# A change to a kernel

A Trainium2 kernel in Tile. Each change is traced through the code before it is run; then its result is given, and at the end why.

## The inputs

From the reference program:

~~~python
D_MODEL = 1024
BATCH = 1
SEQ = 512
DEPTH = 1
MLA_HEADS = 8
MLA_Q_RANK = 384
MLA_KV_RANK = 256
MLA_NOPE_DIM = 64
MLA_ROPE_DIM = 32
MLA_V_DIM = 64
MLA_QK_DIM = MLA_NOPE_DIM + MLA_ROPE_DIM
FOX_HEADS = 8
FOX_HEAD_DIM = 64
FOX_WIDTH = FOX_HEADS * FOX_HEAD_DIM
MIX_WIDTH = MLA_HEADS * MLA_V_DIM + FOX_WIDTH
ROPE_THETA = 10000.0
BLOCK_Q = 128
IN_SPLITS = (MLA_Q_RANK, MLA_KV_RANK, MLA_ROPE_DIM, FOX_WIDTH, FOX_WIDTH, FOX_WIDTH, FOX_HEADS)
IN_WIDTH = sum(IN_SPLITS)
PEER_HEADS = 8
N_KEYS = 128
N_EXPERTS = N_KEYS * N_KEYS
PEER_QDIM = 256
PEER_HALF = PEER_QDIM // 2
PEER_TOPK = 16
PEER_CHUNK = 64
EPS = 1e-6
kernel_name = "hybrid_mla_fox_peer_adaln_layer"
_drawn_inputs = setup_inputs
def setup_inputs(seed: int = 0) -> dict:
    key = jax.random.key(seed)
    ks = jax.random.split(key, 24)
    f32 = jnp.float32
    D = D_MODEL
    def nrm(k, shape, scale):
        return jax.random.normal(k, shape, f32) * scale
    def gain(k, n):
        return 1.0 + 0.02 * jax.random.normal(k, (n,), f32)
    x = jax.random.normal(ks[0], (BATCH, SEQ, D), f32)
    c = jax.random.normal(ks[1], (BATCH, D), f32)
    offset = jax.random.randint(ks[2], (BATCH, 1), 0, 1024, dtype=jnp.int32)
    positions = (offset + jnp.arange(SEQ, dtype=jnp.int32)[None, :]).astype(jnp.int32)
    return {
        "x": x,
        "c": c,
        "positions": positions,
        "w_ada": nrm(ks[3], (D, 6 * D), 0.5 * D ** -0.5),
        "b_ada": nrm(ks[4], (6 * D,), 0.01),
        "norm1_g": gain(ks[5], D),
        "w_in": nrm(ks[6], (D, IN_WIDTH), D ** -0.5),
        "mla_qa_g": gain(ks[7], MLA_Q_RANK),
        "mla_kva_g": gain(ks[8], MLA_KV_RANK),
        "w_uq": nrm(ks[9], (MLA_Q_RANK, MLA_HEADS * MLA_QK_DIM), MLA_Q_RANK ** -0.5),
        "w_ukv": nrm(ks[10], (MLA_KV_RANK, MLA_HEADS * (MLA_NOPE_DIM + MLA_V_DIM)), MLA_KV_RANK ** -0.5),
        "mla_q_g": gain(ks[11], MLA_QK_DIM),
        "mla_k_g": gain(ks[12], MLA_QK_DIM),
        "fox_q_g": gain(ks[13], FOX_HEAD_DIM),
        "fox_k_g": gain(ks[14], FOX_HEAD_DIM),
        "b_f": 2.0 + 0.5 * jax.random.normal(ks[15], (FOX_HEADS,), f32),
        "w_o": nrm(ks[16], (MIX_WIDTH, D), MIX_WIDTH ** -0.5),
        "norm2_g": gain(ks[17], D),
        "w_pq": nrm(ks[18], (D, PEER_HEADS * PEER_QDIM), D ** -0.5),
        "sub_keys": nrm(ks[19], (PEER_HEADS, 2, N_KEYS, PEER_HALF), PEER_HALF ** -0.5),
        "peer_u": nrm(ks[20], (N_EXPERTS, D), D ** -0.5),
        "peer_v": nrm(ks[21], (N_EXPERTS, D), PEER_HEADS ** -0.5),
    }
def setup_inputs(seed=0):
    import zlib
    import numpy as np
    out = dict(_drawn_inputs(seed))
    spreads = {}
    factors = {'b_ada': 5.929,
     'norm1_g': 8.0,
     'mla_qa_g': 8.0,
     'mla_kva_g': 8.0,
     'mla_q_g': 8.0,
     'mla_k_g': 8.0,
     'fox_q_g': 8.0,
     'fox_k_g': 8.0,
     'b_f': 4.512,
     'norm2_g': 6.703}
    for name, (base, spread) in spreads.items():
        noise = np.random.default_rng([zlib.crc32(name.encode()), seed]).standard_normal(out[name].shape)
        drawn = base * np.exp(spread * noise) if base else spread * noise
        out[name] = __import__('jax').numpy.asarray(drawn.astype(out[name].dtype))
    for name, factor in factors.items():
        out[name] = (out[name] * factor).astype(out[name].dtype)
    return out
~~~

## The kernel

This version passes the check below. Parts that the changes do not touch are left out, as marked.

~~~python
import math
from contextlib import ExitStack, nullcontext
import numpy as np
import concourse.bass as bass
import concourse.bacc as bacc
import concourse.tile as tile
from concourse import mybir
from concourse.bass_utils import run_bass_kernel_spmd
F32 = mybir.dt.float32
F32R = mybir.dt.float32r
F16 = mybir.dt.float16
I32 = mybir.dt.int32
U16 = mybir.dt.uint16
AF = mybir.ActivationFunctionType
OP = mybir.AluOpType
AX = mybir.AxisListType
PSUM = bass.MemoryType.PSUM
P = 128
S = 512
D = 1024
KD = D // P
NT = S // P
H = 8
QR, KVR, ND, RD, VD = 384, 256, 64, 32, 64
QK = ND + RD
FD = 64
EPS = 1e-6
NK = 128
TOPK = 16
NE = NK * NK
PAIRS = [(a, b) for a in range(TOPK) for b in range(TOPK) if (a + 1) * (b + 1) <= TOPK]
NP = len(PAIRS)
BIG = 1e30
SPARSE = 3
DENSE = [0, 1, 2]
ND_T = len(DENSE) * P
GT = 16
NG = ND_T // GT
GI = 8
GSCALE = 4096.0
OT = 8
EARLY = 15
AHEAD = 20
def pair_runs():
    runs, col, a = [], 0, 0
    while a < TOPK:
        nb = TOPK // (a + 1)
        a2 = a
        while a2 < TOPK and TOPK // (a2 + 1) == nb:
            a2 += 1
        runs.append((col, a, a2 - a, nb))
        col += (a2 - a) * nb
        a = a2
    return runs
def pipe(tasks, lag=1):
    live, tasks, n = [], iter(tasks), 0
    while True:
        t = next(tasks, None)
        if t is not None:
            live.append((n, t))
        elif not live:
            return
        for s, g in reversed(live):
            if (n - s) % lag == 0 and next(g, live) is live:
                live = [x for x in live if x[1] is not g]
        n += 1
        yield
class Layer:
    def __init__(self, ctx, tc, I, out):
        self.tc, self.nc, self.I, self.out = tc, tc.nc, I, out
        pool = lambda name, bufs=1, **k: ctx.enter_context(tc.tile_pool(name=name, bufs=bufs, **k))
        self.cp = pool("cp")
        self.g8p = pool("g8", 2)
        self.k3p = pool("k3", 6)
        self.k2p = pool("k2", 7)
        self.wk = pool("wk", 2)
        self.ps = pool("ps", 6, space=PSUM)
        self.ps2 = pool("ps2", 2, space=PSUM)
        self.dr = pool("dr", 1, space=bass.MemoryType.DRAM)
        self.ohp = pool("oh", 4)
        self.top = ctx.enter_context(ExitStack())
        self.k4p = self.top.enter_context(tc.tile_pool(name="k4", bufs=12))
        self.q4p = self.top.enter_context(tc.tile_pool(name="q4", bufs=8))
        self.w4p = self.top.enter_context(tc.tile_pool(name="w4", bufs=4))
        self.l4p = self.top.enter_context(tc.tile_pool(name="l4", bufs=4))
    def bank(self, shape=(P, 512), name="bank"):
        return self.ps.tile(list(shape), F32, name=name, tag="bank")
    def bank2(self):
        return self.ps2.tile([P, 512], F32, name="bank2", tag="bank2")
    def k4(self, shape, name, dt=F32):
        return self.k4p.tile(list(shape), dt, name=name, tag="k4")
    def q4(self, shape, name, dt=F32):
        return self.q4p.tile(list(shape), dt, name=name, tag="q4")
    def k3(self, shape, name, dt=F32):
        return self.k3p.tile(list(shape), dt, name=name, tag="k3")
    def k2(self, shape, name, dt=F32):
        return self.k2p.tile(list(shape), dt, name=name, tag="k2")
    def g8(self, shape, name):
        return self.g8p.tile(list(shape), F32, name=name, tag="g")
    def oh(self, shape, name, dt=F32):
        return self.ohp.tile(list(shape), dt, name=name, tag="oh")
    def o4(self, shape, name):
        return self.oh(shape, name, F32)
    def dn(self, shape, name, dt=F32, bufs=1):
        return self.dp.tile(list(shape), dt, name=name, tag=name, bufs=bufs)
    def w4(self, shape, name, dt=F32):
        return self.w4p.tile(list(shape), dt, name=name, tag="w4")
    def l4(self, shape, name, dt=F32):
        return self.l4p.tile(list(shape), dt, name=name, tag="l4")
    def w8(self, shape, name):
        return self.dn(shape, "w8", F32, 4)
    def sm(self, shape, name, dt=F32, bufs=None):
        return self.wk.tile(list(shape), dt, name=name, tag=name, **({"bufs": bufs} if bufs else {}))
    def rsqrt(self, out, ss, n, inv):
        g = self.nc.gpsimd
        t = self.sm([P, 16], "rst", bufs=4)[:, :n]
        g.tensor_scalar(t, ss, inv, EPS, op0=OP.mult, op1=OP.add)
        g.tensor_tensor(out=out, in0=t, in1=self.mhalf[:, :n], op=OP.pow)
    def transposes(self, srcs, evac, rows=P):
        for j0 in range(0, len(srcs), 4):
            n = min(4, len(srcs) - j0)
            pb = self.bank()
            for j in range(n):
                self.nc.tensor.transpose(pb[:rows, j * P:(j + 1) * P], srcs[j0 + j], self.ident)
            evac(j0, n, pb[:rows, :n * P].rearrange("p (n t) -> p n t", n=n))
    def ecopy(self, dst, src, i=0):
        if i % 2:
            self.nc.vector.tensor_copy(dst, src)
        else:
            self.nc.scalar.copy(dst, src)
    def into(self, dst, i=0):
        return lambda j, n, p: self.ecopy(dst[:, j:j + n, :], p, i + j // 4)
    def apart(self, dst, k0):
        def f(j, n, p):
            hi, lo = (t[:, k0 + j:k0 + j + n, :] for t in dst)
            self.nc.scalar.copy(hi, p)
            self.nc.vector.tensor_tensor(out=lo, in0=p, in1=hi, op=OP.subtract)
        return f
    def scaled(self, dst, a, b=None):
        def f(j, n, p):
            for q in range(n):
                d, s, x = dst(j + q), p[:, q, :], j + q
                if x % 2:
                    if b is None:
                        self.nc.vector.tensor_scalar(d, s, a[:, x:x + 1], None, op0=OP.mult)
                    else:
                        self.nc.vector.tensor_scalar(d, s, a[:, x:x + 1], b[:, x:x + 1], op0=OP.mult, op1=OP.add)
                else:
                    self.nc.scalar.activation(d, s, AF.Identity, scale=a[:, x:x + 1],
                                              bias=0.0 if b is None else b[:, x:x + 1])
        return f
    def mm(self, pb, lhs, rhs, kd):
        for k in range(kd):
            self.nc.tensor.matmul(pb, lhs(k), rhs(k), start=(k == 0), stop=(k == kd - 1))
    def setup(self):
        nc, cp, I = self.nc, self.cp, self.I
        v = nc.vector
        self.csb = cp.tile([P, KD], F32, name="csb")
        nc.sync.dma_start(self.csb, I["c"])
        self.cols = cp.tile([P, 6 * KD], F32, name="cols")
        nc.scalar.dma_start(self.cols, I["cols"])
        nc.scalar.activation(self.csb, self.csb, AF.Silu)
        self.x = [None] * NT
        self.wt = {}
        self.mods, self.last_load = {}, None
        self.mhalf = cp.tile([P, 16], F32, name="mhalf")
        v.memset(self.mhalf, -0.5)
        jp = self.k4([P, P], "jp")
        nc.gpsimd.iota(jp, pattern=[[1, P]], base=0, channel_multiplier=-1, allow_small_or_imprecise_dtypes=True)
        self.ident = cp.tile([P, P], F32, name="ident")
        v.tensor_scalar(self.ident, jp, 0.0, None, op0=OP.is_equal)
        self.tri = cp.tile([P, P], F32, name="tri")
        v.tensor_scalar(self.tri, jp, 0.0, None, op0=OP.is_ge)
        self.ones = cp.tile([P, P], F32, name="ones")
        v.memset(self.ones, 1.0)
        self.mask = cp.tile([P, S], F32, name="mask")
        v.memset(self.mask, 0.0)
        v.tensor_scalar(self.mask[:, S - P:], jp, 0.0, BIG, op0=OP.is_gt, op1=OP.mult)
    def tables(self):
        nc, cp, I = self.nc, self.cp, self.I
        v = nc.vector
        self.io = cp.tile([P, P], F32, name="io")
        nc.gpsimd.iota(self.io, pattern=[[1, P]], base=0, channel_multiplier=0, allow_small_or_imprecise_dtypes=True)
        self.io16 = cp.tile([P, NK, OT], F16, name="io16")
        v.tensor_copy(self.io16, self.io[:, :, None].to_broadcast([P, NK, OT]))
        self.qcol_a = cp.tile([QK, 1], F32, name="qcol_a")
        self.qcol_b = cp.tile([FD + 2, 1], F32, name="qcol_b")
        g = cp.tile([ND, 4], F32, name="gcols")
# ... lines 189 to 196 left out
        self.latg = cp.tile([P, 5], F32, name="latg")
        nc.scalar.dma_start(self.latg, I["lat_g"])
        self.bf = cp.tile([P, H], F32, name="bf")
        nc.scalar.dma_start(self.bf, I["b_f"].to_broadcast([P, H]))
        self.logf = [cp.tile([P, H], F32, name=f"logf{i}") for i in range(NT)]
        self.rope_tables()
    def rope_tables(self):
# ... lines 204 to 207 left out
        pos = cp.tile([P, NT], I32, name="pos")
        nc.scalar.dma_start(pos, I["pos"])
        frq = cp.tile([P, hf], F32, name="frq")
# ... lines 211 to 213 left out
        posf = cp.tile([P, NT], F32, name="posf")
# ... lines 215 to 237 left out
        for j, name in enumerate("qk"):
            g1 = rg[:, j * RD:j * RD + hf][:, None, :].to_broadcast([P, NT, hf])
            g2 = rg[:, j * RD + hf:(j + 1) * RD][:, None, :].to_broadcast([P, NT, hf])
            c = cp.tile([P, NT, RD], F32, name="rc_" + name)
            s = cp.tile([P, NT, RD], F32, name="rs_" + name)
            v.tensor_tensor(out=c[:, :, :hf], in0=cs, in1=g1, op=OP.mult)
            v.tensor_tensor(out=c[:, :, hf:], in0=cs, in1=g2, op=OP.mult)
            v.scalar_tensor_tensor(out=s[:, :, :hf], in0=sn, scalar=-1.0, in1=g2, op0=OP.mult, op1=OP.mult)
            v.tensor_tensor(out=s[:, :, hf:], in0=sn, in1=g1, op=OP.mult)
            self.rope[name] = (c, s)
    def load(self, out, in_):
        self.nc.sync.dma_start(out, in_)
    def wload(self, src, alloc):
        kd, n = src.shape[1:]
        step = max(1, (4 if alloc == self.g8 else 2) * 512 // n)
        parts = []
        for k in range(0, kd, step):
            w = alloc([P, min(step, kd - k), n], "w")
            with self.tc.issue_after(self.last_load.ins) if alloc == self.g8 else nullcontext():
                t = self.nc.sync.dma_start(w, src[:, k:min(kd, k + step), :])
            if alloc != self.g8:
                self.last_load = t
            parts.append(w)
        return lambda k: parts[k // step][:, k % step, :]
    def mod_sums(self, w, n=KD):
        v = self.nc.vector
        acc = self.k3([P, 512], "macc")
        v.tensor_scalar(acc, w(0), self.csb[:, 0:1], None, op0=OP.mult)
        for k in range(1, n):
            v.scalar_tensor_tensor(out=acc, in0=w(k), scalar=self.csb[:, k:k + 1], in1=acc, op0=OP.mult, op1=OP.add)
        return acc
    def mod_cols(self, j, name, bias, gain=None, n=KD, halves=(0, 1)):
        nc = self.nc
        t = self.mods[name]
        for half in halves:
            w = self.wload(self.I["w_ada"][j, half], self.g8 if n == KD else self.q4 if half == 0 else self.oh if gain is None else self.l4)
            acc = self.mod_sums(w, n)
            yield
            pb = self.bank2()
            cs = slice(half * 4, half * 4 + 4)
            for q in range(4):
                qs = slice(q * P, (q + 1) * P)
                for k in range(n, KD):
                    nc.tensor.matmul(pb[:, q:q + 1], w(k)[:, qs], self.csb[:, k:k + 1], start=(k == n), stop=False)
                nc.tensor.matmul(pb[:, q:q + 1], acc[:, qs], self.ones[:, 0:1], start=(n == KD), stop=True)
            nc.vector.tensor_tensor(out=t[:, cs], in0=pb[:, :4], in1=self.cols[:, bias * KD:][:, cs], op=OP.add)
            if gain is not None:
                nc.vector.scalar_tensor_tensor(out=t[:, cs], in0=t[:, cs], scalar=1.0,
                                               in1=self.cols[:, gain * KD:][:, cs], op0=OP.add, op1=OP.mult)
    def mod_row(self, j, name, row, new, alloc):
        nc = self.nc
        t = self.mods[name] = new([P, D], name)
        for half in range(2):
            c = slice(half * 512, (half + 1) * 512)
            b = self.k3([P, 512], name + "b")
            acc = self.mod_sums(self.wload(self.I["w_ada"][j, half], alloc))
            self.load(b, self.I["rows"][row:row + 1, c].to_broadcast([P, 512]))
            yield
            pb = self.bank2()
            nc.tensor.matmul(pb, self.ones, acc, start=True, stop=True)
            nc.vector.tensor_tensor(out=t[:, c], in0=pb, in1=b, op=OP.add)
    def normed_T(self, dst, x, a, b):
        nc = self.nc
        h = self.k4([P, D], "xn")
        ss, rstd = self.sm([P, 1], "nss"), self.sm([P, 1], "nrs")
        nc.scalar.activation(h, x, AF.Square, accum_out=ss)
        self.rsqrt(rstd, ss, 1, 1.0 / D)
        nc.vector.tensor_scalar(h, x, rstd, None, op0=OP.mult)
        yield
        self.transposes([h[:, k * P:(k + 1) * P] for k in range(KD)], self.scaled(dst, a, b))
    def weights(self, i, name, alloc):
        if (i // 2, name) not in self.wt:
            self.wt[i // 2, name] = self.wload(self.I[name], alloc)
        return self.wt[i // 2, name]
    def halves(self, i, name, src, engs, new=None):
        if (i // 2, name) not in self.wt:
            kd, n = src.shape[1:]
            his, los = [], []
            for k in range(0, kd, 2):
# ... lines 317 to 319 left out
                self.nc.scalar.copy(hi, w)
                engs[k // 2 % len(engs)].tensor_tensor(out=lo, in0=w, in1=hi, op=OP.subtract)
                his += [hi[:, x, :] for x in range(2)]
                los += [lo[:, x, :] for x in range(2)]
            self.wt[i // 2, name] = his.__getitem__, los.__getitem__
        return self.wt[i // 2, name]
    def mm3(self, pb, lhs, rhs, kd):
        pe = self.nc.tensor
        for k in range(kd):
            (lh, ll), (rh, rl) = (tuple(f(k) for f in t) for t in (lhs, rhs))
            pe.matmul(pb, lh, rh, start=(k == 0), stop=False)
            pe.matmul(pb, lh, rl, start=False, stop=False)
            pe.matmul(pb, ll, rh, start=False, stop=(k == kd - 1))
    def w_in(self, i, name):
        v, g = self.nc.vector, self.nc.gpsimd
        new = {"w_c0": self.oh, "w_c1": self.oh, "w_fq": self.k4, "w_fv": self.oh}.get(name) if i > 1 else None
        return self.halves(i, name, self.I[name], (g, g, v) if i > 1 else (v, g), new)
    def part(self, f, hl, engs):
        for q in range(0, KD, 4):
            hi, lo, src = (t[:, q:q + 4] for t in (*hl, f))
            self.nc.scalar.copy(hi, src)
            engs[q // 4].tensor_tensor(out=lo, in0=src, in1=hi, op=OP.subtract)
    def hidden(self, i, T):
        nc = self.nc
        x = self.k4([P, D], "x")
        self.load(x, self.I["x"][i * P:(i + 1) * P, :])
        f = x.rearrange("p (k t) -> p k t", k=KD)
        yield from self.normed_T(lambda k: f[:, k, :], x, self.mods["a1"], self.mods["b1"])
        T["hT"] = [self.k4([P, KD, P], "hT" + z, F32R) for z in "hl"]
        self.part(f, T["hT"], (nc.vector, nc.gpsimd))
    def times_h(self, pb, i, T, name):
        self.mm3(pb, [lambda k, z=z: T["hT"][z][:, k, :] for z in range(2)], self.w_in(i, name), KD)
    def latent_q(self, i, T):
        nc, v = self.nc, self.nc.vector
        pq = self.bank()
        self.times_h(pq[:, :QR], i, T, "w_c0")
        T["cl"] = cl = self.k3([P, QR + KVR], "cl")
        T["ssl"] = ss = self.sm([P, 3], "ssl", bufs=NT)
        rs = self.sm([P, 1], "rslq")
        nc.scalar.activation(cl[:, :QR], pq[:, :QR], AF.Square, accum_out=ss[:, 0:1], scale=QR ** -0.5)
        self.rsqrt(rs, ss[:, 0:1], 1, 1.0)
        v.tensor_scalar(cl[:, :QR], pq[:, :QR], rs, None, op0=OP.mult)
        yield
# ... lines 363 to 380 left out
    def forget(self, i, T):
# ... lines 382 to 398 left out
        for j in range(i + 1):
            nc.tensor.matmul(pb[:, :H], self.tri if j == i else self.ones, self.logf[j],
                             start=(j == 0), stop=(j == i))
        T["fcum"] = self.sm([P, H], "fcum", bufs=NT)
        v.tensor_copy(T["fcum"], pb[:, :H])
    def mla_tile(self, i, T):
# ... lines 405 to 408 left out
        HQ = H // 2
# ... lines 410 to 427 left out
        for a in range(2):
            hs = slice(a * HQ, (a + 1) * HQ)
            v.tensor_tensor(out=qa[:, hs], in0=q3[a], in1=rs[:, 0, hs][:, :, None].to_broadcast([P, HQ, QK]), op=OP.mult)
        v.tensor_tensor(out=ka[:, :, :ND], in0=k3, in1=rs[:, 1][:, :, None].to_broadcast([P, H, ND]), op=OP.mult)
# ... lines 432 to 452 left out
    def head_transposes(self, dst, src, rows, gain):
        def ev(j, n, p):
            if gain is None:
                self.nc.vector.tensor_copy(dst[:, j:j + n, :], p)
            else:
                self.nc.scalar.activation(dst[:, j:j + n, :], p, AF.Identity, scale=gain)
        self.transposes([src[:, h, :] for h in range(H)], ev, rows)
# ... lines 460 to 476 left out
    def fox_v(self, i, T):
        pb = self.bank()
        self.times_h(pb, i, T, "w_fv")
        T["V"] = self.q4([P, 2, H, VD], "V")
        self.nc.scalar.copy(T["V"][:, 1].rearrange("p h d -> p (h d)"), pb)
        yield
    def head(self, i, T, g, h):
        nc, v = self.nc, self.nc.vector
        n = (i + 1) * P
        Q, K = (("Qa", "Ka"), ("Qb", "Kb"))[g]
        A = T[i].setdefault("att", {})
# ... lines 488 to 491 left out
        for j in range(i + 1):
            nc.tensor.matmul(ps[:, j * P:(j + 1) * P], T[i][Q][:, h, :], T[j][K][:, h, :], start=True, stop=True)
        s = self.k2([P, S], "s")
        v.tensor_tensor_reduce(out=s[:, :n], in0=ps[:, :n], in1=self.mask[:, S - n:], op0=OP.add, op1=OP.min,
# ... lines 496 to 505 left out
        for j in range(i + 1):
            nc.tensor.matmul(po[:, p0:p0 + 2 * VD], pT[:, j, :], T[j]["V"][:, g, h // 2 * 2:h // 2 * 2 + 2, :],
                             start=(j == 0), stop=(j == i))
        if h % 4 < 3:
# ... lines 510 to 524 left out
    def heads(self, i, T):
        return [self.head(i, T, g, h) for g in (1, 0) for h in range(H)]
    def w_o(self, i, half):
        return self.halves(i, f"w_o{half}", self.I["w_o"][half], (self.nc.vector, self.nc.gpsimd))
    def out_proj(self, i, T, half):
        nc = self.nc
        if half == 0:
            self.x[i] = self.k4([P, D], "x1")
            self.load(self.x[i], self.I["x"][i * P:(i + 1) * P, :])
        w = self.w_o(i, half)
        if i == 2 and half == 0:
            self.mods["g1"] = self.k4([P, D], "g1")
            self.load(self.mods["g1"], self.g1d.to_broadcast([P, D]))
        cs = slice(half * 512, (half + 1) * 512)
        pb = self.bank()
        self.mm3(pb, [lambda k, z=z: T["oT"][z][:, k, :] for z in range(2)], w, KD)
        t = self.k2([P, 512], "og")
        nc.vector.tensor_tensor(out=t, in0=pb, in1=self.mods["g1"][:, cs], op=OP.mult)
        (nc.vector if half else nc.gpsimd).tensor_tensor(out=self.x[i][:, cs], in0=self.x[i][:, cs], in1=t, op=OP.add)
        if half == 1:
            nc.scalar.dma_start(self.xd[i], self.x[i])
        yield
    def w_pq(self, i, c):
        v, g = self.nc.vector, self.nc.gpsimd
        return self.halves(i, f"w_pq{c}", self.I["w_pq"][c], (v,) if c == 0 else (v, g))
    def queries(self, group, T, c):
        nc = self.nc
        n = len(group) * P
        G = T[group[0]]
        w = self.w_pq(group[0], c)
        h = [lambda k, z=z: G["h2"][z][k // 4][:, k % 4, :] for z in range(2)]
        keys = self.k2([P, 4, NK], "keys")
        self.load(keys, self.I["keys"][c])
        qT = (self.oh([P, 4, n], "qpT", F32) if group[0] == 0 else self.k4([P, 4, n], "qpT"))
        for j in range(4):
            pb = self.bank()
            self.mm3(pb[:, :n], [lambda k, z=z: w[z](k)[:, j * P:(j + 1) * P] for z in range(2)], h, KD)
            self.ecopy(qT[:, j, :], pb[:, :n], j)
            if j == 1 and c < 3:
                self.w_pq(group[0], c + 1)
            if j < 3:
                yield
        yield
        for a in range(len(group)):
            pb = self.bank()
            for j in range(4):
                nc.tensor.matmul(pb[:, j * NK:(j + 1) * NK], qT[:, j, a * P:(a + 1) * P], keys[:, j, :],
                                 start=True, stop=True)
            i = group[a]
            sc = T[i]["sc", c] = self.k2([P, 4, NK], "sc")
            nc.scalar.copy(sc.rearrange("p a b -> p (a b)"), pb)
    def best(self, i, T, c):
        if c == 0:
            T["tv"] = self.sm([P, H, 2, TOPK], "tv", bufs=2)
            T["ti"] = self.sm([P, H, 2, TOPK], "ti", U16, bufs=2)
        for j in range(4):
            s2 = self.sm([P, NK], "sc2", bufs=1)
            h, z = 2 * c + j // 2, j % 2
            self.top16(T["sc", c][:, j, :], s2, T["tv"][:, h, z], T["ti"][:, h, z])
    def choose(self, i, T, hh):
        if hh == 0:
            T["e"] = tuple(self.cp.tile([P, H, TOPK], dt, name=x + str(i)) for x, dt in (("ids", I32), ("gate", F32)))
            self.chosen[i] = tuple(t.rearrange("p h k -> p (h k)") for t in T["e"])
        hs = slice(4 * hh, 4 * hh + 4)
        yield from self.select(T["tv"][:, hs], T["ti"][:, hs], *(t[:, hs] for t in T["e"]))
    def hidden2(self, i, group, T):
        nc = self.nc
        if i == group[0]:
            new = self.q4 if i else self.k4
            T[i]["h2"] = [[new([P, KD // 2, len(group) * P], x, F32R) for _ in range(2)] for x in ("h2hi", "h2lo")]
        ts = slice(group.index(i) * P, (group.index(i) + 1) * P)
        f = self.x[i].rearrange("p (k t) -> p k t", k=KD)
        yield from self.normed_T(lambda k: f[:, k, :], self.x[i], self.mods["a2"], self.mods["b2"])
        for q in range(2):
            (hi, lo), src = (z[q][:, :, ts] for z in T[group[0]]["h2"]), f[:, 4 * q:4 * q + 4]
            nc.scalar.copy(hi, src)
            nc.gpsimd.tensor_tensor(out=lo, in0=src, in1=hi, op=OP.subtract)
            if i in DENSE:
                for z, h in enumerate((hi, lo)):
                    nc.scalar.dma_start(self.hd[z, :, 4 * q:4 * q + 4, DENSE.index(i) * P:][:, :, :P], h.bitcast(F32))
        if i == SPARSE:
            h2 = self.k4([P, KD, P], "h2")
            self.transposes([f[:, k, :] for k in range(KD)], self.into(h2))
            nc.scalar.dma_start(self.h2d, h2)
    def dense_h2(self):
        nc = self.nc
        self.top.close()
        self.dp = self.top.enter_context(self.tc.tile_pool(name="dense", bufs=1, reuse_waits="tile"))
        self.hhi, self.hlo = ([self.dn([P, KD // 2, ND_T], x + str(q), F32R) for q in range(2)] for x in ("hhi", "hlo"))
        self.us = {0: self.u_load(0)}
        for q in range(2):
            for z, hs in enumerate((self.hhi, self.hlo)):
                nc.gpsimd.dma_start(hs[q], self.hd[z, :, 4 * q:4 * q + 4])
    def top16(self, src, scratch, vals, idx):
        v = self.nc.vector
        v.max(out=vals[:, :8], in_=src)
        v.max_index(out=idx[:, :8], in_max=vals[:, :8], in_values=src)
        v.match_replace(out=scratch, in_to_replace=vals[:, :8], in_values=src, imm_value=-3e38)
        v.max(out=vals[:, 8:], in_=scratch)
        v.max_index(out=idx[:, 8:], in_max=vals[:, 8:], in_values=scratch)
    def select(self, tv, ti, ids, gate):
        nc = self.nc
        v, g = nc.vector, nc.gpsimd
        R = 4
        t1 = self.sm([P, R, 2, TOPK], "tif")
        v.tensor_copy(t1.rearrange("p r z k -> p (r z k)"), ti.rearrange("p h z k -> p (h z k)"))
        v.tensor_scalar(t1[:, :, 0, :], t1[:, :, 0, :], float(NK), None, op0=OP.mult)
        cand, cid = self.sm([P, R, NP], "cand"), self.sm([P, R, NP], "cid")
        for eng, src, dst in ((v, tv, cand), (g, t1, cid)):
# ... lines 634 to 640 left out
        yield
        ts, tp = self.sm([P, R, TOPK], "ts"), self.sm([P, R, TOPK], "tp", U16)
        tpf, idf = self.sm([P, R, TOPK], "tpf"), self.sm([P, R, TOPK], "idf")
        c2 = self.sm([P, NP], "c2")
        for r in range(R):
            self.top16(cand[:, r], c2, ts[:, r], tp[:, r])
        v.tensor_copy(tpf, tp)
        yield
        gs, tg = self.sm([P, R], "gs"), self.sm([P, R, TOPK], "tg")
        g.tensor_tensor(out=tg, in0=ts, in1=ts[:, :, 0:1].to_broadcast([P, R, TOPK]), op=OP.subtract)
        nc.scalar.activation(tg, tg, AF.Exp)
        for r in range(R):
# ... lines 653 to 659 left out
        g.tensor_tensor(out=gate, in0=tg, in1=gs[:, :, None].to_broadcast([P, R, TOPK]), op=OP.mult)
    def gate_matrix(self, i, ids, gate):
        nc = self.nc
        v = nc.vector
        e = self.k3([P, 3, P], "e")
        ei = self.sm([P, 2, P], "ei", I32, bufs=1)
        v.tensor_scalar(ei[:, 0], ids, 7, None, op0=OP.logical_shift_right)
        v.tensor_scalar(ei[:, 1], ids, NK - 1, None, op0=OP.bitwise_and)
        v.tensor_copy(e[:, :2], ei)
        nc.scalar.activation(e[:, 2], gate, AF.Copy, scale=GSCALE)
        eT = self.k3([P, 3, P], "eT")
        pb = self.bank2()
        for q in range(3):
            nc.tensor.transpose(pb[:, q * P:(q + 1) * P], e[:, q], self.ident)
        v.tensor_copy(eT.rearrange("p a b -> p (a b)"), pb[:, :3 * P])
        t0 = DENSE.index(i) * P
        e16 = self.sm([P, 4, P], "e16", F16, bufs=1)
        v.tensor_copy(e16[:, :3], eT[:, :3])
        v.tensor_tensor(out=e16[:, 3], in0=eT[:, 2], in1=e16[:, 2], op=OP.subtract)
        g16 = lambda t: t.rearrange("p (j t) -> p j t", t=OT)
        for c in range(P // GT):
            st = self.g8([P, NK, GT], "gst")
            for q in range(0, GT, OT):
                late = i == DENSE[-1] and q
                o12, hl = (self.dn([P, 2, NK, OT], y, F16, 2) if late else self.oh([P, 2, NK, OT], x, F16)
                           for x, y in (("o12", "vt"), ("ohl", "vhi")))
                bc = lambda z: e16[:, z, c * GT + q:c * GT + q + OT][:, None, :].to_broadcast([P, NK, OT])
                v.tensor_tensor(out=o12[:, 0], in0=self.io16, in1=bc(0), op=OP.is_equal)
                v.tensor_tensor(out=o12[:, 1], in0=self.io16, in1=bc(1), op=OP.is_equal)
                self.last_onehot = v.tensor_tensor(out=hl[:, 0], in0=o12[:, 0], in1=bc(2), op=OP.mult)
                nc.gpsimd.tensor_tensor(out=hl[:, 1], in0=o12[:, 0], in1=bc(3), op=OP.mult)
                for t4 in range(0, OT, 4):
                    pb = self.bank2()
                    for t in range(4):
                        for z in range(2):
                            nc.tensor.matmul(pb[:, t * P:(t + 1) * P], o12[:, 1, :, t4 + t], hl[:, z, :, t4 + t],
                                             start=(z == 0), stop=(z == 1))
                    nc.scalar.activation(st[:, :, q + t4:q + t4 + 4].rearrange("p i t -> p t i"),
                                         pb.rearrange("p (t i) -> p t i", t=4), AF.Copy, scale=1.0 / GSCALE)
                yield
            g = t0 // GT + c
            nc.scalar.dma_start(self.G[:, :, g].rearrange("b j i t -> j b i t"), st.rearrange("j (b i) t -> j b i t", i=GI))
    def gather(self, table, ids, k):
        t = self.oh([P, D], "gat", F32)
        self.nc.gpsimd.indirect_dma_start(out=t, out_offset=None, in_=self.I[table],
                                          in_offset=bass.IndirectOffsetOnAxis(ap=ids[:, k:k + 1], axis=0))
        return t
    def sparse_steps(self, i):
        nc = self.nc
        v = nc.vector
        n = H * TOPK
        ids, gate = self.chosen[i]
        a = self.cp.tile([P, n], F32, name="sact")
        w = self.cp.tile([P, n], F32, name="swgt")
        self.y = self.dn([P, D], "y")
        scr = self.k3([P, D], "scr", mybir.dt.bfloat16)
        h2 = self.dn([P, D], "h2")
        self.load(h2, self.h2d.rearrange("p k t -> p (k t)"))
        for b in range(0, n + TOPK, TOPK):
            for q in range(TOPK):
                if b < n:
                    k = b + q
                    u = self.gather("peer_u", ids, k)
                    v.tensor_tensor_reduce(out=scr, in0=u, in1=h2, op0=OP.mult, op1=OP.add, scale=1.0, scalar=0.0,
                                           accum_out=a[:, k:k + 1])
                    yield
                if b:
                    k = b - TOPK + q
                    t = self.gather("peer_v", ids, k)
                    if k == 0:
                        v.tensor_scalar(self.y, t, w[:, 0:1], None, op0=OP.mult)
                    else:
                        v.scalar_tensor_tensor(out=self.y, in0=t, scalar=w[:, k:k + 1], in1=self.y,
                                               op0=OP.mult, op1=OP.add)
                    yield
            if b < n:
                s = slice(b, b + TOPK)
                nc.scalar.activation(w[:, s], a[:, s], AF.Gelu_apprx_tanh)
                v.tensor_tensor(out=w[:, s], in0=w[:, s], in1=gate[:, s], op=OP.mult)
    def split(self, src, name, eng):
        nc = self.nc
        hi, lo = (self.dn(src.shape, name + x, F32R, 2) for x in ("hi", "lo"))
        nc.scalar.copy(hi, src)
        eng.tensor_tensor(out=lo, in0=src, in1=hi, op=OP.subtract)
        return hi, lo
    def dense(self):
        self.ge = {}
        self.acc = None
        self.dense_h2()
        u = AHEAD
        for b in range(AHEAD):
            self.dense_u(b)
            yield
        for b in range(NK):
            self.dense_v(b)
            if u < NK and (u < b + 3 or b % 3 == 2 and u < max(EARLY, b + 1) + 6):
                self.dense_u(u)
                u += 1
            yield
    def u_load(self, b):
        ut = self.dn([P, KD, P], "ut", bufs=2)
        self.load(ut, self.I["peer_uT"][b])
        return self.split(ut, "u", self.nc.gpsimd if 0 < b < 11 else self.nc.vector)
    def dense_u(self, b):
        nc = self.nc
        pe = nc.tensor
        uh, ul = self.us.pop(b) if b in self.us else self.u_load(b)
        pa = self.bank() if b < AHEAD else self.bank2()
        A = pa[:, :ND_T]
        for k in range(KD):
            hh, hl = self.hhi[k // 4][:, k % 4, :], self.hlo[k // 4][:, k % 4, :]
            pe.matmul(A, uh[:, k, :], hh, start=(k == 0), stop=False)
            pe.matmul(A, uh[:, k, :], hl, start=False, stop=False)
            pe.matmul(A, ul[:, k, :], hh, start=False, stop=(k == KD - 1))
        if b >= EARLY:
            self.ge[b] = self.k2([P, ND_T], "ge")
        else:
            if b % 5 == 0:
                self.geb = self.w8([P, 5, ND_T], "ge5")
            self.ge[b] = self.geb[:, b % 5]
        nc.scalar.activation(self.ge[b], A, AF.Gelu_apprx_tanh)
    def gates_in(self, n):
        self.gtn = [(self.w8 if n % 2 else self.g8)([P, NG // 2, GI, GT], "gt") for _ in range(2)]
        for z in range(2):
            self.load(self.gtn[z], self.G[n, :, z * (NG // 2):(z + 1) * (NG // 2)])
    def dense_v(self, b):
        nc, I = self.nc, self.I
        if b == 0:
            self.gates_in(0)
        if b % GI == 0:
            self.gt = self.gtn
        if b % GI == 4 and b + 4 < NK:
            self.gates_in(b // GI + 1)
        vt = self.dn([P, D], "vt", bufs=2)
        self.load(vt, I["peer_v"][b * P:(b + 1) * P, :])
        vh, vl = self.split(vt, "v", nc.gpsimd if b < 10 else nc.vector)
        w = self.ge.pop(b)
        grp = lambda t: t.rearrange("p (z g t) -> p z g t", z=2, t=GT)
        for z in range(2):
            nc.vector.tensor_tensor(out=grp(w)[:, z], in0=grp(w)[:, z], in1=self.gt[z][:, :, b % GI, :], op=OP.mult)
        whl = self.k3([P, 2, ND_T], "whl", F32R)
        wh, wl = whl[:, 0], whl[:, 1]
        nc.scalar.copy(wh, w)
        nc.vector.tensor_tensor(out=wl, in0=w, in1=wh, op=OP.subtract)
        if self.acc is None:
            self.acc = [[self.bank(name="acc") for _ in range(2)] for _ in DENSE]
        for t in range(len(DENSE)):
            ts = slice(t * P, (t + 1) * P)
            for w, v in ((wh, vh), (wh, vl), (wl, vh)):
                for half in range(2):
                    nc.tensor.matmul(self.acc[t][half], w[:, ts], v[:, half * 512:(half + 1) * 512],
                                     start=(b == 0 and w is wh and v is vh), stop=(b == NK - 1 and w is wl))
    def finish(self, i, parts, g2):
        nc = self.nc
        y, x = self.oh([P, D], "fy", F32), self.dn([P, D], "uv"[i % 2] + "t", bufs=2)
        self.load(x, self.xd[i])
        for half, p in enumerate(parts):
            cs = slice(half * 512, (half + 1) * 512)
            nc.vector.tensor_tensor(out=y[:, cs], in0=p, in1=g2[:, cs], op=OP.mult)
            (nc.vector if half else nc.gpsimd).tensor_tensor(out=y[:, cs], in0=y[:, cs], in1=x[:, cs], op=OP.add)
            nc.scalar.dma_start(self.out[i * P:(i + 1) * P, cs], y[:, cs])
    def build(self):
        nc = self.nc
        self.setup()
        T = [{} for _ in range(NT)]
        self.hd = self.dr.tile([2, P, KD, ND_T], F32, name="hd")
        self.G = self.dr.tile([NK // GI, P, NG, GI, GT], F32, name="G")
        self.h2d = self.dr.tile([P, KD, P], F32, name="h2d")
        self.g1d = self.dr.tile([1, D], F32, name="g1d")
        self.xd = [self.dr.tile([P, D], F32, name=f"xd{i}") for i in range(NT)]
        self.chosen = {}
        def run(g):
            for _ in g:
                pass
        def base(group):
            each = lambda f, *a: [f(i, T[i], *a) for i in group]
            return (each(self.latent_q) + each(self.latent_k) + each(self.fox_qk, 0) + each(self.fox_qk, 1)
                    + each(self.fox_v) + each(self.mla_tile))
        def hiddens(group):
            return [self.hidden(i, T[i]) for i in group]
        def outs(group):
            return [self.out_proj(i, T[i], half) for half in range(2) for i in group]
        def seconds(group):
            return [self.hidden2(i, group, T) for i in group]
        def prep(f, *a):
            f(*a)
            yield
        def scores(group):
            for i in range(4):
                yield self.queries(group, T, i)
        def seq(*gs):
            for g in gs:
                yield from g
        def weave(main, fill, n, skip=0, every=1, rest=True):
            for m, _ in enumerate(main):
                if m >= skip and (m - skip) % every == 0:
                    for _ in range(n):
                        next(fill, None)
            if rest:
                run(fill)
        def spread(g, n):
            for _ in g:
                for _ in range(n):
                    yield
        def idle(n):
            for _ in range(n):
                yield
        def top(i, c):
            self.best(i, T[i], c)
            yield
        def pick(i, hh):
            yield from self.choose(i, T[i], hh)
        def behind(g):
            while True:
                with self.tc.issue_after(self.last_onehot.ins):
                    if next(g, g) is g:
                        return
                yield
        def gates(i):
            yield from self.gate_matrix(i, *self.chosen[i])
        def spill():
            nc.sync.dma_start(self.g1d, self.mods["g1"][0:1, :])
            yield
        h0, h1 = hiddens([0, 1])
        for x in ("a1", "b1", "a2", "b2"):
            self.mods[x] = self.cp.tile([P, KD], F32, name=x)
        m = [f for half in range(2) for f in (self.mod_cols(0, "b1", 0, None, 7, (half,)),
                                              self.mod_cols(1, "a1", 1, 4, 7, (half,)))]
        for g in (m[0], h0, h1, m[1], m[0], m[2], m[1], m[3], m[2], m[3], h0, h1):
            next(g, None)
        self.tables()
        weave(pipe(base([0, 1]) + self.heads(0, T) + self.heads(1, T), 3),
              spread(seq(self.mod_row(2, "g1", 0, self.k4, self.g8), spill(), self.mod_cols(3, "b2", 2), self.mod_cols(4, "a2", 3, 5), idle(0)), 2), 1, 8)
        b23, o01 = base([2, 3]), outs([0, 1])
        run(pipe(o01[:3] + hiddens([2, 3]) + o01[3:] + seconds([0, 1]) + b23[:4] + [prep(self.w_pq, 0, 0)], 3))
        weave(seq(*scores([0, 1])), seq(top(0, 0), top(1, 0), idle(2), top(0, 1), top(1, 1), pick(0, 0), top(0, 2)), 1, 5)
        fill = seq(top(1, 2), top(0, 3), pick(0, 1), top(1, 3), gates(0), pick(1, 0), pick(1, 1), gates(1))
        weave(pipe(b23[4:] + self.heads(2, T) + self.heads(3, T), 2), fill, 1)
        run(pipe(outs([2, 3]) + [prep(self.w_pq, 2, 0)] + seconds([2, 3]), 2))
        weave(seq(*scores([2, 3])), seq(top(2, 0), top(3, 0), idle(2), top(2, 1), top(3, 1), pick(2, 0), top(2, 2)), 1, 5)
        dense = self.dense()
        next(dense)
        weave(seq(top(2, 3), pick(2, 1)), dense, 1, 0, 1, False)
        for _ in range(4):
            next(dense)
        weave(gates(2), dense, 1, 1, 2, False)
        sparse = seq(top(3, 2), top(3, 3), behind(pick(3, 0)), behind(pick(3, 1)), self.sparse_steps(SPARSE))
        g2 = spread(self.mod_row(5, "g2", 1, self.o4, self.o4), 5)
        for n, _ in enumerate(dense):
            for _ in range(1 if n < 16 else 3 if n % 2 else 2):
                next(sparse, None)
            if n > NK - 12:
                next(g2, None)
        run(sparse)
        run(g2)
        g2 = self.mods["g2"]
        self.finish(SPARSE, [self.y[:, :512], self.y[:, 512:]], g2)
        for t, i in enumerate(DENSE):
            self.finish(i, self.acc[t], g2)
def layout(x, c, positions, w_ada, b_ada, norm1_g, w_in, mla_qa_g, mla_kva_g, w_uq, w_ukv, mla_q_g, mla_k_g,
           fox_q_g, fox_k_g, b_f, w_o, norm2_g, w_pq, sub_keys, peer_u, peer_v):
    A = np.ascontiguousarray
    a = lambda t: np.asarray(t)
    kp = lambda w: A(a(w).reshape(-1, P, w.shape[-1]).transpose(1, 0, 2))
    w_in = a(w_in)
    b = np.cumsum([0, QR, KVR, RD, H * FD, H * FD, H * FD, H])
    part = [w_in[:, b[j]:b[j + 1]] for j in range(7)]
    cols = lambda w, n: A(a(w).reshape(KD, P, -1, n).transpose(2, 1, 0, 3))
    kv = a(w_ukv).reshape(KVR, H, 2, ND).transpose(0, 2, 1, 3).reshape(KVR, 2 * H * ND)
    ba = a(b_ada).reshape(6, D)
    return {
        "x": A(a(x).reshape(S, D)),
        "c": A(a(c).reshape(KD, P).T),
        "pos": A(a(positions).astype(np.int32, copy=False).reshape(NT, P).T),
        "cols": A(np.concatenate([ba[0], ba[1], ba[3], ba[4], a(norm1_g), a(norm2_g)]).reshape(-1, P).T),
        "rows": A(ba[[2, 5]]),
        "w_ada": A(a(w_ada).reshape(KD, P, 6, 2, 512).transpose(2, 3, 1, 0, 4)),
        "w_c0": kp(part[0]),
        "w_c1": kp(np.concatenate([part[1], part[2], part[6]], axis=1)),
        "w_fq": kp(part[3]), "w_fk": kp(part[4]), "w_fv": kp(part[5]),
        "lat_g": A(np.concatenate([a(mla_qa_g), a(mla_kva_g)]).reshape(5, P).T),
        "w_uq": kp(a(w_uq)), "w_ukv": kp(kv),
        "gcols": A(np.stack([a(mla_q_g)[:ND], a(mla_k_g)[:ND], a(fox_q_g), a(fox_k_g)], axis=1)),
        "rope_g": A(np.concatenate([a(mla_q_g)[ND:], a(mla_k_g)[ND:]]).reshape(1, -1)),
        "inv_freq": (10000.0 ** (-np.arange(0, RD, 2, dtype=np.float32) / RD)).astype(np.float32).reshape(1, -1),
        "b_f": A(a(b_f).reshape(1, -1)),
        "w_o": cols(w_o, 512), "w_pq": cols(w_pq, 512),
        "keys": A(a(sub_keys).reshape(4, 4, NK, P).transpose(0, 3, 1, 2)),
        "peer_u": A(a(peer_u)), "peer_v": A(a(peer_v)),
        "peer_uT": A(a(peer_u).reshape(NK, NK, KD, P).transpose(0, 3, 2, 1)),
    }
def kernel(**inputs):
    arrays = layout(**inputs)
    nc = bacc.Bacc("TRN2", target_bir_lowering=False, num_devices=1)
    I = {n: nc.dram_tensor("in_" + n, v.shape, mybir.dt.from_np(v.dtype), kind="ExternalInput").ap()
         for n, v in arrays.items()}
    out = nc.dram_tensor("out_0", (S, D), F32, kind="ExternalOutput").ap()
    with tile.TileContext(nc, schedule_with_timeline_sim=True) as tc, ExitStack() as ctx:
        Layer(ctx, tc, I, out).build()
    r = run_bass_kernel_spmd(nc, [{"in_" + n: v for n, v in arrays.items()}], core_ids=[0])
    return r.results[0]["out_0"].reshape(1, S, D)
~~~

## The check

Each version is built for the chip and then run in the instruction-level simulator with its race detector on. The run must end, and the outputs must be finite and agree with the reference within bounds. A version can fail by a data race, a semaphore race, a deadlock, NaN or inf, wrong values, a read of memory that it has not written, or a refusal by the build. The simulator fills memory that was never written with NaN and refuses most reads of bytes that still belong to an earlier tile. Tile gives a tile its slot at its first write; tiles of one tag take their slots in the order in which the code first writes them, while other ready work may be reordered; a deadlock over slots is found when the kernel is built.

## Change 1, to the kernel above

~~~diff
--- before.py
+++ after.py
@@ -41,6 +41,7 @@
 OT = 8
 EARLY = 15
 AHEAD = 20
+G2_FROM = 112
 def pair_runs():
     runs, col, a = [], 0, 0
     while a < TOPK:
@@ -744,14 +745,22 @@
         return hi, lo
     def dense(self):
         self.ge = {}
-        self.acc = None
+        self.acc, self.vs = None, {}
         self.dense_h2()
         u = AHEAD
         for b in range(AHEAD):
             self.dense_u(b)
             yield
         for b in range(NK):
-            self.dense_v(b)
+            self.v_in(b)
+            if b < NK - 2:
+                for t in range(len(DENSE)):
+                    self.v_mm(b, t)
+            elif b == NK - 1:
+                for t in range(len(DENSE)):
+                    self.v_mm(b - 1, t)
+                    self.v_mm(b, t)
+                    self.finish(DENSE[t], self.acc[t], self.mods["g2"])
             if u < NK and (u < b + 3 or b % 3 == 2 and u < max(EARLY, b + 1) + 6):
                 self.dense_u(u)
                 u += 1
@@ -782,7 +791,7 @@
         self.gtn = [(self.w8 if n % 2 else self.g8)([P, NG // 2, GI, GT], "gt") for _ in range(2)]
         for z in range(2):
             self.load(self.gtn[z], self.G[n, :, z * (NG // 2):(z + 1) * (NG // 2)])
-    def dense_v(self, b):
+    def v_in(self, b):
         nc, I = self.nc, self.I
         if b == 0:
             self.gates_in(0)
@@ -803,12 +812,13 @@
         nc.vector.tensor_tensor(out=wl, in0=w, in1=wh, op=OP.subtract)
         if self.acc is None:
             self.acc = [[self.bank(name="acc") for _ in range(2)] for _ in DENSE]
-        for t in range(len(DENSE)):
-            ts = slice(t * P, (t + 1) * P)
-            for w, v in ((wh, vh), (wh, vl), (wl, vh)):
-                for half in range(2):
-                    nc.tensor.matmul(self.acc[t][half], w[:, ts], v[:, half * 512:(half + 1) * 512],
-                                     start=(b == 0 and w is wh and v is vh), stop=(b == NK - 1 and w is wl))
+        self.vs[b] = (wh, vh), (wh, vl), (wl, vh)
+    def v_mm(self, b, t):
+        ts = slice(t * P, (t + 1) * P)
+        for n, (w, v) in enumerate(self.vs[b]):
+            for half in range(2):
+                self.nc.tensor.matmul(self.acc[t][half], w[:, ts], v[:, half * 512:(half + 1) * 512],
+                                      start=(b == n == 0), stop=(b == NK - 1 and n == 2))
     def finish(self, i, parts, g2):
         nc = self.nc
         y, x = self.oh([P, D], "fy", F32), self.dn([P, D], "uv"[i % 2] + "t", bufs=2)
@@ -818,6 +828,9 @@
             nc.vector.tensor_tensor(out=y[:, cs], in0=p, in1=g2[:, cs], op=OP.mult)
             (nc.vector if half else nc.gpsimd).tensor_tensor(out=y[:, cs], in0=y[:, cs], in1=x[:, cs], op=OP.add)
             nc.scalar.dma_start(self.out[i * P:(i + 1) * P, cs], y[:, cs])
+    def finish_sparse(self):
+        self.finish(SPARSE, [self.y[:, :512], self.y[:, 512:]], self.mods["g2"])
+        yield
     def build(self):
         nc = self.nc
         self.setup()
@@ -908,14 +921,11 @@
         for n, _ in enumerate(dense):
             for _ in range(1 if n < 16 else 3 if n % 2 else 2):
                 next(sparse, None)
-            if n > NK - 12:
+            if n >= G2_FROM:
                 next(g2, None)
-        run(sparse)
-        run(g2)
-        g2 = self.mods["g2"]
-        self.finish(SPARSE, [self.y[:, :512], self.y[:, 512:]], g2)
-        for t, i in enumerate(DENSE):
-            self.finish(i, self.acc[t], g2)
+            if n == NK - 4:
+                run(g2)
+                run(seq(sparse, self.finish_sparse()))
 def layout(x, c, positions, w_ada, b_ada, norm1_g, w_in, mla_qa_g, mla_kva_g, w_uq, w_ukv, mla_q_g, mla_k_g,
            fox_q_g, fox_k_g, b_f, w_o, norm2_g, w_pq, sub_keys, peer_u, peer_v):
     A = np.ascontiguousarray
~~~

### Trace

1. The diff, hunk by hunk.
 - `G2_FROM = 112` is a new Python constant.
 - `dense` gains `self.vs = {}`. `dense_v` becomes `v_in(b)` plus `v_mm(b, t)`; b = 126's matmuls move to b = 127, where each t also calls `finish`.
 - `dense_v` is renamed `v_in`; its loads, split and gating stay (tags `vt`, `vhi`, `vlo`, `whl` in k3).
 - The matmul nest moves into `v_mm`, with new start and stop expressions on the six `acc` banks.
 - `finish_sparse` is a generator that calls `finish(SPARSE, ...)` with `self.mods["g2"]`.
 - The driver starts `g2` at n >= 112 (was n > 116). At n == 124 it runs out `g2`, then sparse, then `finish_sparse`. The tail after the loop is removed. Tags touched: `oh`, `k3`, `bank2`, `bank`, `vhi`, `vlo`, `vt`, `ut`.

2. Mapping n to b. `dense` yields 20 + 128 = 148 times. Before the loop: `next(dense)` takes 1. The weave over `top(2, 3), pick(2, 1)` takes 1 + 2 = 3 by the printed yields of `select` (partly left out). The four `next` take 4. `gates(2)` yields 8·2 = 16 times and the weave advances at m = 1, 3, ..., 15, so 8. Total 16 by the printed yields. On that count n = 0 is yield 16, a `dense_u`, and for n >= 4 the step is b = n − 4. The last is then n = 131 at b = 127, and n == 124 is b = 120. A few extra yields in unseen lines would only bring b = 127 nearer to 124, so the margin is at most seven steps.

3. Is `g2` complete before `finish` reads it? `mod_row` yields twice and `spread(..., 5)` gives 10 yields. The `next` at n = 112 traces half 0's loads and `mod_sums`. n = 117 traces half 0's matmul and the write `out=t[:, c]`, then half 1's loads and sums. n = 122 traces half 1's write and ends the generator. `self.mods["g2"]` is assigned in the first step. Both 512-column halves are therefore written in trace order before n = 124 and before b = 127. `run(g2)` then has nothing left. Even seven unseen yields would leave n = 122 before the end.

4. Is sparse complete before `finish_sparse` reads `self.y`? Its yields, by the printed lines of `select`: two tops 2, two `pick` 4, `sparse_steps` 16 + 7·32 + 16 = 256, giving 262. Advances: n < 16 gives 16; each pair from n = 16 gives 5. After n = 113 that is 16 + 245 = 261, so by that count it ends during n = 114. The `run(seq(sparse, self.finish_sparse()))` call exhausts whatever remains anyway, and `finish_sparse` comes after it in `seq`. All 1024 columns of `y` are written at k = 0 and accumulated up to k = 127.

5. Slots of tag `oh` (4). The new overlap starts at n = 112, where peer gathers and `g2`'s weights now mix. Each weight part is `[P, 2, 512]`, four parts per half. Could a cycle arise? At n = 112 the earlier gathers are already consumed in trace order by DVE, and four parts can take all four slots. `mod_sums` reads `w(0)` to `w(7)` in order and needs only `csb`, a k3 slot and these loads. Later gathers then take the released slots. At n = 117 gathers are over; `g2` takes one slot for good and half 1 has three for four parts. The fourth part waits for `w(0)` and `w(1)` to be read, which do not depend on the fourth. No cycle. Afterwards three slots serve four `fy` tiles; each is freed when its output DMAs end, which depend on nothing later.

6. k3 has six slots. Live around n = 112 to 117: `scr`, `macc`, `g2b` and about two `whl`. At the end `whl` of 126 and 127 are both live, with `macc`, `g2b` and `scr` already past their last reader. That fits.

7. Delay of b = 126. `vhi` and `vlo` have two slots each. `v_in(126)` takes the slots of 124 and `v_in(127)` those of 125; `v_mm(124, ·)` and `v_mm(125, ·)` are traced before, since `b < NK - 2` admits b up to 125. At b = 127 the pairs of 126 and 127 fill exactly two slots, and no third is asked for before they are read. Does holding all entries in `self.vs` keep slots alive? `self.wt` likewise holds tiles whose slots serve later ones, and a release depends on the accessors, not on a Python reference. That closes it.

8. Are all matmuls issued, once each? b = 0 to 125 directly; b = 126 issues nothing in its own trip; b = 127 issues `v_mm(126, t)` then `v_mm(127, t)` for t = 0, 1, 2. That is 128 per tile.
 Flags: `start=(b == n == 0)` is true only for b = 0 and the first pair, once per half, each half having its own bank. The old condition picked the same matmul. `stop` is at b = 127, n = 2, the `(wl, vh)` pair. The Trainium skill's page on PSUM says that `first_mm` clears bits over its bank; each accumulation group has a bank of its own, so none clears another's.

9. First write of `acc`: allocated in `v_in(0)`, six tiles of tag `bank`, written first in `v_mm(0, 0)` onward in the order [0][0], [0][1], [1][0] and so on. All earlier `bank` users (`dense_u` for b < 20) come before. Later `dense_u` and `mod_row` use `bank2`, whose two slots are each freed by one activation or add.

10. Bank conflict at the end. `finish(DENSE[0], ...)` lets DVE read `acc[0]` while PE writes `acc[1]`. The Trainium skill's PSUM page has a collision arise on a shared bank × quadrant; these are different banks. The read of `acc[0]` follows `v_mm(127, 0)` through the tracked dependency on the tile. Operands: DVE takes one PSUM input `p` and one SBUF input `g2[:, cs]`. The GpSimd add at half 0 takes only `y` and `x`, both in SBUF.

11. `vt` and `ut`. `finish(3)` takes a `vt` slot between the `v_in` of n = 124 and that of n = 125. Its tile is freed by the two adds, which need `y`, `g2` and `xd[3]`, all produced earlier. At b = 127, `finish(0)` and `finish(2)` take `ut`, `finish(1)` takes `vt`; is a `dense_u` still to come? `u < b + 3` drives u to 128 by b = 125 at the latest, so no `ut` load follows, and `v_in(127)`'s `vt` is already traced. `[P, D]` and `[P, KD, P]` are both 4096 bytes per partition.

12. The removed tail: every finish is replaced, SPARSE once at n = 124 and DENSE once each at b = 127. All 512 rows are written, each half by its own DMA. The pool `dp` is still open then.

13. Forecast. Nothing found leads to a failure. The riskiest new access is the read of `self.mods["g2"]` inside `dense` at b = 127. It is closed by `if n >= G2_FROM: next(g2, None)`, which finishes both halves by n = 122, before b = 127. The remaining risk is in slot scheduling over `oh` during the new overlap. The version is expected to pass.

Verdict before the run: it passes the check (chance of passing: 88 in 100).

### Result

The version passed the check.

## Why change 1 passed

A near version read memory that it had not written, or went out of bounds:

~~~text
RuntimeError: Attempt to read data for sbuf tensor g2_15865 (id: 2230) accessed memory that's potentially conflicting with
  - gat_16182 (line 102, 
~~~

From that version to this one:

~~~diff
--- before.py
+++ after.py
@@ -919,5 +919,4 @@
         sparse = seq(top(3, 2), top(3, 3), behind(pick(3, 0)), behind(pick(3, 1)), self.sparse_steps(SPARSE))
         g2 = spread(self.mod_row(5, "g2", 1, self.o4, self.o4), 5)
-        sparse = seq(sparse, self.finish_sparse())
         for n, _ in enumerate(dense):
             for _ in range(1 if n < 16 else 3 if n % 2 else 2):
@@ -927,5 +926,5 @@
             if n == NK - 4:
                 run(g2)
-                run(sparse)
+                run(seq(sparse, self.finish_sparse()))
 def layout(x, c, positions, w_ada, b_ada, norm1_g, w_in, mla_qa_g, mla_kva_g, w_uq, w_ukv, mla_q_g, mla_k_g,
            fox_q_g, fox_k_g, b_f, w_o, norm2_g, w_pq, sub_keys, peer_u, peer_v):
~~~

The fragile access is `finish_sparse` reading `self.mods["g2"]`. `mod_row` stores the tile under that name at its first step (n = 112), but its first write, `out=t[:, c]` for half 0, is traced only at n = 117, and half 1's at n = 122, because `spread(..., 5)` puts four idle advances between real ones. The name exists before the bytes do.

The passing loop calls `run(seq(sparse, self.finish_sparse()))` only under `if n == NK - 4`, after `run(g2)`. At n = 124 both halves are already traced.

The near version wrapped `sparse` before the loop. By printed yields sparse has 262 advances: 261 are used through n = 113, and n = 114 makes two, so by that count the 263rd enters `finish_sparse` there, before g2's first write. The read then precedes the write in trace order, so nothing makes it wait. The message fits: a read of `g2_15865` met bytes of `gat_16182`, a tile of the same tag `oh`. The message does not name the reading instruction; likely it is the multiply by `g2[:, cs]` in `finish`.

The deciding rule is that a read which precedes the tile's write in trace order has nothing that makes it wait for that write; the message is consistent with it and with the stated rule that a tile gets its slot at its first write, and the loop counts come from the code.

On a chip. No chip run of this version is shown, and a pass in the simulator leaves that open.

The trace in hindsight. The forecast was right. Step 3 decided it, with the order stated in step 1, `g2` run out before the sparse finish: both halves of g2 are traced by n = 122, before n = 124. Recounted, the 10 yields, 262 advances, 261 after n = 113, 132 loop trips and b = 127 at n = 131 all agree with the printed code. 

Step 4 tested `finish_sparse` only for `self.y`, and step 13 named the b = 127 read, which comes later, rather than the n = 124 read, which has two steps of margin. The result settles the doubt over `oh` slots in the overlap. The counts in steps 2 and 4 take the left-out lines of `select` to hold no further yield; step 2 allows for a few more, and in step 4 the `run` call covers any that remain.

To carry over. When a tile's consumer and its producer are separate generators advanced in one loop, count the advances to the consumer's read and to the producer's first write of those bytes; a name already stored in a dictionary shows only that the tile was declared.
